# A change to a kernel

A Trainium2 kernel in raw Bass. Each change is traced through the code before it is run; then its result is given, and at the end why.

## The inputs

From the reference program:

~~~python
D_MODEL = 1024
BATCH = 1
SEQ = 256
DEPTH = 4
N_MIXERS = 3
N_A = (DEPTH + 2) // 3
N_B = (DEPTH + 1) // 3
N_C = DEPTH // 3
N_HEADS = 16
HEAD_DIM = D_MODEL // N_HEADS
D_FF = ((8 * D_MODEL // 3 + 127) // 128) * 128
ROPE_THETA = 500000.0
ROT_DIM = HEAD_DIM // 4
Q_BLOCK = 128
EPS = 1e-6
NEG = -1e30
MOBA_BLOCK = 256
MOBA_TOPK = 3
MOBA_Q_CHUNK = 32
MLA_Q_RANK = 384
MLA_KV_RANK = 256
MLA_NOPE = 64
MLA_ROPE = 32
MLA_V = 64
MLA_IN = MLA_Q_RANK + MLA_KV_RANK + MLA_ROPE
DEPTH_2 = 2
H_A = 4
DH_A = 64
W_A = H_A * 2 * DH_A
ROPE_THETA_2 = 10000.0
H_B = 8
N_B_2 = 64
W_B = H_B * N_B_2
R_W = 64
R_A = 64
R_G = 160
RWKV_LN_EPS = 64e-5
H_C = 4
DK_C = 128
DV_C = 128
W_C = H_C * DK_C
HGRN_CHUNK = 32
D_FF_2 = 2816
N_MOD = 9
P_A = 3 * W_A
P_B = 3 * W_B + R_W + R_A + R_G
P_C = 4 * W_C
P_G = 3 * D_MODEL
P_TOTAL = P_A + P_B + P_C + P_G
_drawn_inputs = setup_inputs
def setup_inputs(seed=0):
    out = dict(first_inputs(seed))
    for name, value in second_inputs(seed + 1).items():
        if name != "x":
            out[name + "_2"] = value
    return out
def setup_inputs(seed=0):
    import zlib
    import numpy as np
    out = dict(_drawn_inputs(seed))
    spreads = {}
    factors = {'norm_ffn1': 3.247,
     'norm_ffn2': 3.848,
     'mla_q_norm': 8.0,
     'mla_kv_norm': 8.0,
     'final_norm': 2.759,
     'norm_w_2': 6.021,
     'qk_norm_w_2': 22.105,
     'lambda_qk_2': 5.908,
     'subln_w_2': 200.0,
     'rwkv_w2_2': 4.087,
     'rwkv_a0_2': 8.0,
     'rwkv_k_k_2': 200.0,
     'rwkv_k_a_2': 4.399,
     'rwkv_ln_w_2': 200.0,
     'rwkv_ln_b_2': 200.0,
     'hgrn_lower_bounds_2': 8.0,
     'hgrn_norm_w_2': 37.126}
    for name, (base, spread) in spreads.items():
        noise = np.random.default_rng([zlib.crc32(name.encode()), seed]).standard_normal(out[name].shape)
        drawn = base * np.exp(spread * noise) if base else spread * noise
        out[name] = __import__('jax').numpy.asarray(drawn.astype(out[name].dtype))
    for name, factor in factors.items():
        out[name] = (out[name] * factor).astype(out[name].dtype)
    return out
~~~

## The kernel

This version passes the check below. Parts that the changes do not touch are left out, as marked.

~~~python
import math
from contextlib import ExitStack
import numpy as np
import concourse.bass as bass
from concourse import mybir
F32 = mybir.dt.float32
F32R = mybir.dt.float32r
I32 = mybir.dt.int32
ALU = mybir.AluOpType
ACT = mybir.ActivationFunctionType
AX = mybir.AxisListType
P = 128
# ... lines 13 to 15 left out
NT = SEQ // P
# ... lines 17 to 25 left out
N_PAIRS = N_HEADS // 2
# ... lines 27 to 33 left out
H_A, DH_A = 4, 64
# ... lines 35 to 45 left out
BLK = 64
# ... lines 47 to 62 left out
class Step:
    def __init__(self, s, j=None):
        self.s, self.j = s, j
    def n(self, per=1, add=0):
        fixed = per * self.s + add
        return fixed if self.j is None else fixed + self.j * (2 * per)
    def half(self, per, add=0):
        fixed = per * (self.s // 2) + add
        return fixed if self.j is None else fixed + self.j * per
    def plus(self, k):
        return Step(self.s + k, self.j)
    @property
    def odd(self):
        return self.s % 2
class Events:
    def __init__(self, sem, *names):
        self.sem, self.first, self.order = sem, {}, []
        for name, times in names:
            self.first[name] = len(self.order) + 1
            self.order += [name] * times
        self.raised = 0
    def at(self, layer, name, k=0):
        return self.sem, layer * len(self.order) + self.first[name] + k
# ... lines 86 to 89 left out
class Counts:
    def __init__(self):
        self.load = 0
# ... lines 93 to 113 left out
        self.first = 0
# ... lines 115 to 117 left out
    def dmas(self, w, per):
        first = self.first + (self.first + w.s) % 2
        fixed = DMA * (self.landed[w.odd] + per * ((w.s - first) // 2 + 1))
        return fixed if w.j is None else fixed + w.j * (DMA * per)
    def loaded(self, loads, per):
        for w in range(self.first, self.first + loads):
            self.landed[w % 2] += per
        self.load = self.first = self.first + loads
def run_steps(engine, total, head, tail, step):
    for k in range(head):
        step(k, None)
    if total > head + tail:
        with engine.Fori(0, (total - head - tail) // 2) as j:
            for k in (head, head + 1):
                step(k, j)
    for k in range(total - tail, total):
        step(k, None)
def program(nc, A, out):
    ctx = ExitStack()
    with ctx:
# ... lines 138 to 330 left out
        proj_done = sem("proj_done")
# ... lines 332 to 337 left out
        x_split, act_split = sem("x_split"), sem("act_split")
# ... lines 339 to 350 left out
        at_ev, at_prep = sem("at_ev"), sem("at_prep")
# ... lines 352 to 428 left out
        def _(pool):
# ... lines 430 to 501 left out
            def mod_part(i):
                first, last = i * MOD_TILES, (i + 1) * MOD_TILES
                pool.wait_ge(ff_act, 2 * FF_STEPS * i + 4)
                for k in range(first, last):
# ... lines 506 to 513 left out
                    if k == first and i:
                        pool.wait_ge(mod_summed, i)
                    nc.gpsimd.tensor_tensor(mod_acc[k - first], tile[:, 0], tile[:, 1],
# ... lines 517 to 569 left out
        @block.sync
        def _(sp):
            n = Counts()
            def room(st):
                if st.s >= 2:
                    sp.wait_ge(proj_done, st.n(2, -2))
            def ffn(gate, up, down, lead, after=None, small=None, pairs=None):
                def columns(f, w, d, gate=gate, up=up, dst=None, behind_ffn=True):
                    if dst is None:
                        if behind_ffn:
                            sp.wait_ge(rest_read, d.n(1, -1))
                        else:
                            room(w)
                        dst = wproj[w.odd][:, :]
                    dst = dst.rearrange("p (c n) -> p c n", c=KC)
                    for half in range(2):
                        rows = slice(half * BC, (half + 1) * BC)
                        for k, src in enumerate((gate, up)):
                            sp.dma_start(dst[:, rows, k * FFB:(k + 1) * FFB],
                                         src.rearrange("(c p) n -> p c n", p=P)[:, rows, bass.ds(f.n(FFB), FFB)]
                                         ).then_inc(f_in[d.odd][half], DMA)
                def rows(f, d):
                    if d.s >= 2:
                        sp.wait_ge(ff_down, d.n(1, -1))
                    sp.dma_start(wdown[d.odd][:], down.rearrange("(f c p) n -> f p c n", p=P, c=2)[
                        bass.ds(f.n(), 1)].rearrange("f p c n -> (f p) c n")).then_inc(d_in[d.odd], DMA)
                if lead:
                    columns(Step(0), Step(n.load), Step(n.ffn),
                            dst=early[1 - n.load % 2] if n.load else None, behind_ffn=False)
                def load(f, w, d):
                    columns(f.plus(1), w.plus(1), d.plus(1), behind_ffn=f.j is not None or f.s > 0 or not lead)
                    rows(f, d)
                    if small is not None and f.j is None and f.s == 0:
                        small()
                run_steps(sp, FF_STEPS - 1, 2, 0, lambda k, j:
                          load(Step(k, j), Step(n.load + k, j), Step(n.ffn + k, j)))
                if after is not None:
                    columns(Step(0), Step(n.load + FF_STEPS), Step(n.ffn + FF_STEPS), *after)
                if pairs is not None:
                    heads_in_halves(pairs, Step(0), Step(n.load + FF_STEPS))
                rows(Step(FF_STEPS - 1), Step(n.ffn + FF_STEPS - 1))
                n.load += FF_STEPS
# ... lines 612 to 618 stand in the diff
                        sp.dma_start(dst[:, :, s], src[:, :, s, bass.ds(i.n(P), P)]).then_inc(w_in[w.odd], DMA)
                run_steps(sp, pairs, 0, 0, lambda k, j: load(Step(k, j), Step(n.load + k, j)))
                n.load += pairs
            def heads_in_halves(w_qkv, i, w):
                room(w)
                dst = wproj[w.odd][:, 0:PAIR_COLS].rearrange("p (c s n) -> p c s n", c=KC, s=3)
                src = w_qkv.rearrange("(c p) (s n) -> p c s n", p=P, s=3)
                for half in range(2):
                    chunks = slice(half * BC, (half + 1) * BC)
                    for s in range(3):
                        sp.dma_start(dst[:, chunks, s], src[:, chunks, s, bass.ds(i.n(P), P)]
                                     ).then_inc(pair_in[w.odd][half], DMA)
            def more_heads(w_qkv):
                for k in range(1, N_PAIRS):
                    heads_in_halves(w_qkv, Step(k), Step(n.load + k))
                n.load += N_PAIRS
            def heads_mla(w_uq, w_ukv):
                def load(i, w):
                    room(w)
                    buf = wproj[w.odd]
                    sp.dma_start(buf[:, 0:576].rearrange("p (c n) -> p c n", c=3),
                                 w_uq.rearrange("(c p) n -> p c n", p=P)[:, :, bass.ds(i.n(192), 192)]
                                 ).then_inc(w_in[w.odd], DMA)
                    sp.dma_start(buf[:, 576:1088].rearrange("p (c n) -> p c n", c=2),
                                 w_ukv.rearrange("(c p) n -> p c n", p=P)[:, :, bass.ds(i.n(256), 256)]
                                 ).then_inc(w_in[w.odd], DMA)
                run_steps(sp, N_PAIRS, 0, 0, lambda k, j: load(Step(k, j), Step(n.load + k, j)))
                n.load += N_PAIRS
            def linear(w, blocks):
                kc = w.shape[0] // P
                for lo, width in blocks:
                    st = Step(n.load)
                    room(st)
                    dst = wproj[st.odd][:, 0:kc * width].rearrange("p (c n) -> p c n", c=kc)
                    src = w.rearrange("(c p) n -> p c n", p=P)
                    mid = kc // 2
                    for a, b in ((0, mid), (mid, kc)):
                        sp.dma_start(dst[:, a:b], src[:, a:b, lo:lo + width]).then_inc(w_in[st.odd], DMA)
                    n.load += 1
            def gate_block(l, b, w, lo):
                st = Step(n.load)
                if b < 2:
                    room(st)
                elif b == 2:
                    sp.wait_ge(proj_done, 2 * (st.s - 2) + 2)
                elif b == 4:
                    sp.wait_ge(*hg_o.at(l, "o", n_lv - 1))
                else:
                    last_of = {6: 2, 8: 4, 10: 8, 12: 6}
                    sp.wait_ge(hy_read, (HYB - 1) * l + (b - 2 if b % 2 else last_of[b]))
# ... lines 669 to 671 left out
                for half in range(2):
                    chunks = slice(half * kc // 2, (half + 1) * kc // 2)
                    sp.dma_start(dst[:, chunks], src[:, chunks, lo:lo + 512]).then_inc(hy_in[hybrid_landed(l, b)[0]][half], DMA)
                n.load += 1
            sp.dma_start(hid[:], A["x"].rearrange("b (t p) d -> p (b t) d", p=P)).then_inc(x_in, DMA)
# ... lines 677 to 680 left out
            def small_loads():
                def row(i, at, vector):
                    rows = vector.shape[0] // P
                    sp.dma_start(vec_row[at:at + rows, i, :],
                                 vector.rearrange("(r f) -> r f", f=P)).then_inc(rest_in, DMA)
                sp.wait_ge(ident_ready, 1)
                for l in range(DEPTH_2):
                    whole = 14 * P
                    row(1 + l, VEC_2["mu"], A["rwkv_mu_2"][l, 0:whole])
                    sp.dma_start(vec_row[VEC_2["mu"] + 14:VEC_2["mu"] + 15, 1 + l, 0:P_B - whole],
# ... lines 691 to 700 left out
                with nc.allow_non_contiguous_dma("256 positions, once"):
                    sp.dma_start(pos_i[:, :], A["positions_2"].rearrange("b (t p) -> p (b t)", p=P)).then_inc(const_in, DMA)
                sp.dma_start(grow[:, :], A["final_norm"].rearrange("(a d) -> a d", a=1).broadcast_to([P, D])).then_inc(const_in, DMA)
                sp.dma_start(freq[:, :], A["rope_freq"].rearrange("(a d) -> a d", a=1).broadcast_to([P, NROPE])).then_inc(const_in, DMA)
                sp.dma_start(qkw[:].rearrange("p a b c -> p (a b c)"), A["qk_norm_w_2"].rearrange("a b c -> (a b c)").unsqueeze(0)
                              .broadcast_to([P, DEPTH_2 * 2 * DH_A])).then_inc(const_in, DMA)
                sp.dma_start(lqk[:].rearrange("p a b c -> p (a b c)"), A["lambda_qk_2"].rearrange("a b c -> (a b c)").unsqueeze(0)
                              .broadcast_to([P, DEPTH_2 * 4 * DH_A])).then_inc(const_in, DMA)
            for l in range(DEPTH):
# ... lines 710 to 715 left out
                elif l % 3 == 1:
# ... lines 717 to 739 left out
        def _(pe):
# ... lines 741 to 761 left out
            def turn_x(t, scaled):
# ... lines 763 to 765 left out
                elif n.hidden == 0:
# ... lines 767 to 780 left out
            def project(w, t, lhsT, rhs, kc, dmas=2, mid=None, ps=None, entering=False):
                if t == 0:
                    pe.wait_ge(w_in[w.odd], n.dmas(w, dmas))
                for c in range(kc):
                    if entering and c % BC == 0:
                        x_here(t, c // BC)
                    if mid is not None and c == (kc - 2 if entering else kc // 2):
                        mid()
                    last = nc.tensor.matmul((ps or proj_ps[t])[:, 0:rhs.shape[2]], lhsT[:, c, t * P:(t + 1) * P],
                                            rhs[:, c, :], start=(c == 0), stop=(c == kc - 1))
                last.then_inc(proj_done, 1)
            def split_product(ps, lhsT, rhs, first, final):
                (a, a_lo), (b, b_lo) = lhsT, rhs
                nc.tensor.matmul(ps, rounded(a_lo), rounded(b), start=first, stop=False, skip_group_check=True)
                nc.tensor.matmul(ps, rounded(a), rounded(b_lo), start=False, stop=False, skip_group_check=True)
                return nc.tensor.matmul(ps, rounded(a), rounded(b), start=False, stop=final, skip_group_check=True)
            def ffn(scaled, then=None, rows={}, besides=None, sums=MOD_COLS):
                def gate_up(st, w, t, mid=None, entering=False):
# ... lines 799 to 804 left out
                    def products(of_x, of_w, start, stop):
                        for c in range(KC):
                            if entering and start:
                                pe.wait_ge(x_rounded, 16 * n.entries + 8 * t + 1 + c)
                            if entering and of_x == "lo" and c % BC == 0:
# ... lines 810 to 816 left out
                    if t == 0 and entering and scaled:
                        products("hi", "hi", True, False)
                        products("hi", "lo", False, False)
                        products("lo", "hi", False, True).then_inc(proj_done, 1)
                        mid()
                    elif t == 0:
                        products("hi", "hi", True, False)
                        if entering:
                            mid()
                        products("lo", "hi", False, False)
                        products("hi", "lo", False, True).then_inc(proj_done, 1)
                    else:
                        products("hi", "lo", True, False).then_inc(rest_read, 1)
                        products("hi", "hi", False, False)
                        products("lo", "hi", False, True).then_inc(proj_done, 1)
# ... lines 832 to 841 left out
                def down(st, first, final, rows=range(NT), chunks=range(2)):
                    pe.wait_ge(act_split, st.n(1, 1))
                    pe.wait_ge(rows_lo, st.n(1, 1))
                    for t in rows:
                        for c in chunks:
                            for h in range(2):
                                toks = slice((c * NT + t) * P, (c * NT + t + 1) * P)
                                outs = slice(h * 512, (h + 1) * 512)
                                last = split_product(down_ps[2 * t + h][:, :],
                                                     (actT_hi[st.odd][:, toks], actT_lo[st.odd][:, toks]),
                                                     (wdown_hi[st.odd][:, c, outs], wdown_lo[st.odd][:, c, outs]),
                                                     first and c == 0, final and c == 1)
# ... lines 854 to 857 left out
                    elif final:
                        last.then_inc(ff_half, 1)
                def step(st, w, first, row=None):
# ... lines 861 to 863 left out
                    down(st.plus(-1), first, False)
# ... lines 865 to 869 left out
                gate_up(Step(n.ffn), Step(n.load), 1, entering=True)
# ... lines 871 to 891 left out
                elif sums < MOD_COLS:
# ... lines 893 to 905 left out
            def linear(src, kc, blocks, mid=None):
                turned()
                for lo, width in blocks:
                    w = Step(n.load)
                    rhs = wproj[w.odd][:, 0:kc * width].rearrange("p (c n) -> p c n", c=kc)
                    for t in range(NT):
                        if n.lin:
                            pe.wait_ge(ln_ev, 2 * n.lin - 1 + t)
                        project(w, t, src, rhs, kc, mid=mid if t == NT - 1 and (lo, width) == blocks[-1] else None)
                    n.loaded(1, 2)
                    n.lin += 1
            def attend(kind, mid=None):
                heads_cat = kind == "mla"
                dk = MLA_QH if heads_cat else DH
                first, loads = n.pair, n.load
                pairs = N_PAIRS
                def pair_at(k):
                    return Step(first + k)
                def load_at(k):
                    return Step(loads + k)
                def free_bank(k, t):
                    if first + k >= 1:
                        pe.wait_ge(at_ev, pair_at(k).n(2, -1 + t))
                def rounded_pass(k, t, of_x, of_w):
# ... lines 930 to 948 left out
                    if closes:
                        last.then_inc(proj_done, 1)
                def project_rounded(k, t, mid=None):
                    rounded_pass(k, t, "hi", "hi")
                    if mid is not None:
                        mid()
                    rounded_pass(k, t, "lo", "hi")
                    rounded_pass(k, t, "hi", "lo")
                def project_queries(k, t):
                    w = load_at(k)
                    free_bank(k, t)
                    if t == 0:
                        pe.wait_ge(w_in[w.odd], n.dmas(w, 2))
# ... lines 962 to 965 left out
                def project_latents(k, t):
# ... lines 967 to 971 left out
                    last.then_inc(proj_done, 1)
                def qkv_of(k):
                    return qkv[k % 3]
                def turn_pair(k):
                    i = pair_at(k)
                    if kind == "sb":
                        pe.wait_ge(at_ev, i.n(2, 2))
# ... lines 979 to 988 left out
                def turn_head(k, hd):
                    i = pair_at(k)
# ... lines 991 to 1000 left out
                def scores(k):
                    i = pair_at(k)
# ... lines 1003 to 1019 left out
                def turn_probs(k, hd):
                    i = pair_at(k)
# ... lines 1022 to 1031 left out
                def values(k):
                    i = pair_at(k)
# ... lines 1034 to 1045 left out
                def out_chunks(t, chunks):
# ... lines 1047 to 1052 left out
                    for c in chunks:
                        pe.wait_ge(at_o, first + c + 1)
                        last = nc.tensor.matmul(proj_ps[t][:, :], o_all[:, c, t * P:(t + 1) * P], rhs[:, c, :],
                                                start=(c == 0), stop=(c == KC - 1), skip_group_check=True)
                    if chunks[-1] == KC - 1:
                        last.then_inc(proj_done, 1)
# ... lines 1059 to 1061 left out
                def rounded_pairs():
                    project_rounded(0, 0, mid)
# ... lines 1064 to 1072 left out
                    for k in range(pairs):
# ... lines 1074 to 1084 left out
                        elif k + 1 < pairs:
# ... lines 1086 to 1094 left out
                        elif k + 1 < pairs:
# ... lines 1096 to 1105 left out
                def latent_pairs():
# ... lines 1107 to 1114 left out
                    for k in range(pairs):
# ... lines 1116 to 1118 left out
                        elif k + 1 == pairs:
                            out_chunks(1, range(1, 5))
                        if k:
                            values(k - 1)
                        if k + 1 < pairs:
                            turn_head(k + 1, 0)
                        if k + 2 < pairs:
                            project_queries(k + 2, 1)
                        elif k + 1 < pairs:
                            out_chunks(0, range(0, 5))
                        else:
                            out_chunks(0, range(5, 6))
                            out_chunks(1, range(5, 6))
                        if k + 1 < pairs:
                            turn_head(k + 1, 1)
                        if k + 2 < pairs:
                            project_latents(k + 2, 1)
                        elif k + 1 < pairs:
                            out_chunks(1, range(0, 1))
                        turn_probs(k, 0)
                        turn_probs(k, 1)
                        if k + 1 < pairs:
                            scores(k + 1)
                if heads_cat:
                    turned()
                    latent_pairs()
                else:
                    rounded_pairs()
                out_chunks(0, range(6, 7))
                values(pairs - 1)
                out_chunks(1, range(6, 7))
                out_chunks(0, range(7, 8))
                out_chunks(1, range(7, 8))
                n.pair += pairs
                n.loaded(pairs, 2 if heads_cat else 0)
                if not heads_cat:
                    n.entries += 1
                    n.split += pairs
                if kind == "sb":
                    n.sb += pairs
                n.loaded(1, 2)
                n.lin += 1
            def attend_diff(l, mid):
                pairs, done = H_A, n.diff
# ... lines 1163 to 1174 stand in the diff
                    for s in range(2):
                        for t in range(NT):
                            at = (s * NT + t) * P
                            last = nc.tensor.transpose(turn_ps[:, at:at + P], qkv[k % 3][:, t, s * P:(s + 1) * P],
                                                       ident[:, :])
                    last.then_inc(at_turn, 1)
                def scores(k):
                    pe.wait_ge(at_turned, pair_at(k).n(1, 1))
                    for hd in range(2):
                        pe.wait_ge(at_l, pair_at(k).n(2, -1 + hd))
                        m = qkT[DH * hd:DH * (hd + 1), 0]
                        for t in range(NT):
                            last = nc.tensor.matmul(down_ps[hd][:, t * SEQ:(t + 1) * SEQ], m[:, t * P:(t + 1) * P],
                                                    m[:, SEQ:2 * SEQ], start=True, stop=True)
                        last.then_inc(at_s, 1)
                def turn_mixed(k):
                    pe.wait_ge(df_mixed, done + k + 1)
                    if k:
                        pe.wait_ge(df_copied, done + k)
                    for at, (t, kt) in enumerate(((0, 0), (1, 0), (1, 1))):
                        last = nc.tensor.transpose(down_ps[2][:, at * P:(at + 1) * P],
                                                   score[:, 0, t, kt * P:(kt + 1) * P], ident[:, :])
                    last.then_inc(df_turned, 1)
                def weigh(k):
                    pe.wait_ge(df_copied, done + k + 1)
                    pe.wait_ge(at_o, pair_at(k).n())
                    values = [qkv[k % 3][:, t, 256:384] for t in range(NT)]
                    nc.tensor.matmul(aux_ps[:, 0:P], probT[:, 0, 0:P], values[0], start=True, stop=True)
                    nc.tensor.matmul(aux_ps[:, P:SEQ], probT[:, 0, P:2 * P], values[0], start=True, stop=False)
                    nc.tensor.matmul(aux_ps[:, P:SEQ], probT[:, 0, 2 * P:3 * P], values[1], start=False,
                                     stop=True).then_inc(df_values, 1)
                def hgrn_queries(half):
                    w = Step(loads + pairs)
                    if half == 0:
                        pe.wait_ge(w_in[w.odd], DMA * (n.landed[w.odd] + 3 * pairs // 2 + 2))
                    pe.wait_ge(at_ev, pair_at(pairs - 1).n(2, 1 + half))
                    slot = wproj[w.odd][:, :].rearrange("p (c n) -> p c n", c=KC)
                    for q in range(2 * half, 2 * half + 2):
                        for c in range(KC):
                            last = nc.tensor.matmul(proj_ps[half][:, (q % 2) * SEQ:(q % 2 + 1) * SEQ],
# ... lines 1215 to 1223 stand in the diff
                scores(0)
                project_pair(2, 1)
                turn_pair(1)
                project_pair(3, 0)
                turn_mixed(0)
                scores(1)
                weigh(0)
                project_pair(3, 1)
                turn_pair(2)
                hgrn_queries(0)
                turn_mixed(1)
                scores(2)
                weigh(1)
                turn_pair(3)
                hgrn_queries(1)
                n.loaded(pairs, 3)
                n.loaded(1, 2)
                n.lin += 1
                turn_mixed(2)
                scores(3)
                weigh(2)
                low_rank = RWKV_BLOCKS[RWKV_ORDER[0]]
                project_half(low_rank, 0)
                turn_mixed(3)
                project_half(low_rank, 1)
                n.loaded(1, 2)
                n.lin += 1
                weigh(3)
                n.pair += pairs
                n.diff += pairs
            def out_proj(kc):
                n.hidden += 1
                linear(o_all, kc, WO_BLOCKS[1:], lambda: turn_x(0, False))
            def mla():
                x_here(0)
                turn_x(1, False)
                x_here(1)
                linear(xT, KC, MLA_BLOCKS)
                mod_sums(mod_ps, range(MOD_FIRST, MOD_FIRST + 6))
                pe.wait_ge(nm_scaled, n.scaled + 2)
                n.scaled += 2
                turn(5)
                attend("mla")
                out_proj(KC)
            def project_half(block, half, banks=proj_ps, free=False):
                w, width = Step(n.load), block[1]
                slot = wproj[w.odd][:, 0:KC * width].rearrange("p (c n) -> p c n", c=KC)
                if half == 0:
                    pe.wait_ge(w_in[w.odd], n.dmas(w, 2))
# ... lines 1273 to 1282 left out
                last.then_inc(proj_done, 1)
# ... lines 1284 to 1289 left out
            def mod_sums(ps, columns=range(MOD_COLS), begun=True):
# ... lines 1291 to 1298 left out
                elif columns[0] == 0 and begun:
# ... lines 1300 to 1479 left out
            def split_linear(l, b, x, w_x, kc, mid=None):
# ... lines 1481 to 1484 left out
                def products(t, of_x, of_w, start, stop):
                    for c in range(kc):
                        if t == 0 and c % (kc // 2) == 0:
# ... lines 1488 to 1490 left out
                            elif of_w == "lo":
# ... lines 1492 to 1501 left out
                products(0, "hi", "lo", False, True).then_inc(proj_done, 1)
# ... lines 1503 to 1505 left out
                if mid is not None:
                    mid()
                products(1, "lo", "hi", False, True).then_inc(proj_done, 1)
                n.loaded(1, 0)
                n.lin += 1
            def hgrn(l):
                def values(i):
# ... lines 1513 to 1515 left out
                    for t in range(NT):
                        for c in range(BC):
# ... lines 1518 to 1522 left out
                            elif t == 1:
# ... lines 1524 to 1529 left out
                for t in range(NT):
# ... lines 1531 to 1536 left out
                    last.then_inc(proj_done, 1)
# ... lines 1538 to 1618 left out
        def _(act):
            n = Counts()
            def square(t, final=False):
                if n.hidden == 0:
                    act.wait_ge(x_in, DMA)
                elif final:
# ... lines 1625 to 1661 left out
            def copy_odd(kc, gain=None, bias=None, dst=xT):
                for g in range(1, (kc + 1) // 2, 2):
                    act.wait_ge(tr_odd, n.odd + 1)
                    for c in range(2 * g, min(2 * g + 2, kc)):
# ... lines 1666 to 1668 left out
                        elif bias is None:
# ... lines 1670 to 1675 left out
            def ffn(scaled, lead, ffn_next, gain, final=False, besides={}, pairs_next=False):
                def step(k, st, w):
                    if k == FF_STEPS - 1:
                        round_rows(st)
                    for t in range(NT):
                        if k == 0:
                            round_columns(st.plus(1), w.plus(1), parts=[t])
                        act.wait_ge(proj_done, w.n(2, 1 + t))
# ... lines 1684 to 1719 left out
                run_steps(act, FF_STEPS, 3, 2, lambda k, j: step(k, Step(n.ffn + k, j), Step(n.load + k, j)))
                n.ffn += FF_STEPS
                n.load += FF_STEPS
            def evacuate(i, w, t, dst, width, scale=None):
                act.wait_ge(proj_done, w.n(2, 1 + t))
                if i.s >= 3:
                    act.wait_ge(at_pv, i.n(2, -4))
                if scale is None:
                    nc.scalar.copy(dst[:, t, 0:width], proj_ps[t][:, 0:width]).then_inc(at_ev, 1)
                else:
                    nc.scalar.activation(dst[:, t, 0:width], proj_ps[t][:, 0:width], ACT.Copy,
                                         scale=scale).then_inc(at_ev, 1)
# ... lines 1732 to 1736 left out
            def attend(kind):
                first, loads, sticks = n.pair, n.load, n.sb
                pairs = N_PAIRS
                def pair_at(k):
                    return Step(first + k)
                def evac(k, t):
                    if k < pairs:
                        evacuate(pair_at(k), Step(loads + k), t, qkv[k % 3], 448 if kind == "mla" else 384,
                                 None if kind == "mla" else rstd[:, t:t + 1])
                def copy_qk(k):
                    if k < pairs:
                        i = pair_at(k)
# ... lines 1749 to 1752 left out
                def copy_head(k, hd):
                    if k < pairs:
                        i = pair_at(k)
# ... lines 1756 to 1761 left out
                def softplus_tails(k):
                    i = pair_at(k)
# ... lines 1764 to 1776 left out
                def weights(k, hd):
                    i = pair_at(k)
# ... lines 1779 to 1786 left out
                def round_half(k, half):
                    if k < pairs:
                        round_pair(Step(n.split + k), Step(loads + k), [half])
                if kind == "sb":
                    nc.scalar.preload_act_table_set("natural_log_exp_and_others")
                evac(0, 0)
                evac(0, 1)
                if kind == "mla":
                    evac(1, 0)
                    evac(1, 1)
# ... lines 1797 to 1799 left out
                    copy_qk(0)
                    round_half(2, 0)
                for k in range(pairs):
                    if kind == "sb":
                        softplus_tails(k)
                        evac(k + 1, 0)
                        round_half(k + 2, 1)
                        evac(k + 1, 1)
                        exp_arg(k, 0)
                        exp_arg(k, 1)
                        copy_qk(k + 1)
                        copy_pt(pair_at(k), 0)
                        round_half(k + 3, 0)
                        copy_pt(pair_at(k), 1)
                    elif kind == "moba":
                        evac(k + 1, 0)
                        round_half(k + 2, 1)
                        weights(k, 0)
                        weights(k, 1)
                        evac(k + 1, 1)
                        copy_qk(k + 1)
                        copy_pt(pair_at(k), 0)
                        copy_pt(pair_at(k), 1)
                        round_half(k + 3, 0)
                    else:
                        weights(k, 0)
                        copy_head(k + 1, 0)
                        weights(k, 1)
                        copy_head(k + 1, 1)
                        evac(k + 2, 0)
                        evac(k + 2, 1)
                        copy_pt(pair_at(k), 0)
                        copy_pt(pair_at(k), 1)
                n.pair += pairs
                n.load += pairs
                if kind != "mla":
                    n.split += pairs
                if kind == "sb":
                    n.sb += pairs
            def attend_diff(l):
                pairs, done = H_A, n.diff
                first, loads = n.pair, n.load
# ... lines 1842 to 1848 stand in the diff
                def copy_qk(k):
                    act.wait_ge(at_turn, pair_at(k).n(1, 1))
                    act.wait_ge(at_s, pair_at(k).n(2))
                    nc.scalar.copy(qkT[:, 0, :], turn_ps[:, :]).then_inc(at_turned, 1)
                def weights(k):
                    for hd in range(2):
                        act.wait_ge(at_l, pair_at(k).n(2, 1 + hd))
                        if done + k:
                            act.wait_ge(df_mixed, done + k)
                        for t in range(NT):
                            scores = score[:, hd, t, 0:(t + 1) * P]
                            last = nc.scalar.activation(scores, scores, ACT.Exp, bias=negmax[:, hd, t:t + 1],
                                                        accum_out=rowsum[:, hd, t:t + 1])
                        last.then_inc(at_e, 1)
                def copy_mixed(k):
                    act.wait_ge(df_turned, done + k + 1)
                    if done + k:
                        act.wait_ge(df_values, done + k)
                    nc.scalar.copy(probT[:, 0, :], down_ps[2][:, 0:384]).then_inc(df_copied, 1)
# ... lines 1868 to 1876 stand in the diff
                evac(2, 1)
                copy_qk(1)
                copy_mixed(0)
                evac(3, 0)
                weights(1)
                evac(3, 1)
                copy_qk(2)
                keep_queries(0)
                copy_mixed(1)
                copy_qk(3)
                weights(2)
                copy_mixed(2)
                keep_queries(1)
                n.load += pairs + 1
                n.lin += 1
                weights(3)
                shift(0, 0)
                copy_mixed(3)
                shift(0, 1)
                n.pair += pairs
                n.diff += pairs
            def shift(i, half):
                b = RWKV_ORDER[i]
                act.wait_ge(proj_done, 2 * n.load + 1 + half)
                for q, dst in shift_places(b, half):
                    m = min(P, RWKV_BLOCKS[b][1] - (2 * half + q) * P)
                    at = 4 * b + 2 * half + q
                    last = nc.scalar.activation(dst[0:m], proj_ps[half][0:m, q * SEQ:(q + 1) * SEQ],
                                                ACT.Copy, scale=one_less[0:m, at:at + 1])
                last.then_inc(shift_part, 1)
                if half == 1:
                    n.load += 1
                    n.lin += 1
            def skip_linear(blocks):
                n.load += len(blocks)
                n.lin += len(blocks)
            def out_proj(kc):
                skip_linear(WO_BLOCKS)
                n.hidden += 1
            def mla():
                for b, (lo, width) in enumerate(MLA_BLOCKS):
                    for t in range(NT):
                        act.wait_ge(proj_done, 2 * n.load + 1 + t)
# ... lines 1920 to 1933 left out
            def keep(dst, banks, halves):
                for half in halves:
                    act.wait_ge(proj_done, 2 * n.load + 1 + half)
# ... lines 1937 to 1940 left out
            def rwkv(l):
# ... lines 1942 to 1965 left out
                for i in range(1, len(RWKV_ORDER)):
# ... lines 1967 to 1971 left out
                    elif i == 2:
# ... lines 1973 to 2013 left out
            def round_block(l, b, halves=range(2)):
                st = Step(n.load + b)
                kc = BC if b % 2 and b < 12 else KC
                if 2 < b < 12 and b % 2:
                    act.wait_ge(proj_done, 2 * (n.load + b - 2) + 2)
# ... lines 2019 to 2024 left out
            def hgrn(l):
# ... lines 2026 to 2040 left out
                for i, m in enumerate(LEVELS + [P]):
# ... lines 2042 to 2047 left out
                    if i == 0:
                        act.drain()
                        for t in range(NT):
                            act.wait_ge(proj_done, 2 * n.load + 1 + t)
# ... lines 2052 to 2070 left out
            def hybrid(l):
# ... lines 2072 to 2074 left out
                for b in range(0, 12, 2):
                    for t in range(NT if b else 0):
                        if t == 0:
                            act.wait_ge(ln_ev, 2 * (n.lin + b))
                        act.wait_ge(proj_done, 2 * (n.load + b) + 1 + t)
# ... lines 2080 to 2175 left out
        def _(v):
# ... lines 2177 to 2195 left out
            def take_x(t, gain, hi_parts=None, rest=True):
# ... lines 2197 to 2209 left out
                for h in (1, 0) if hi_parts else (0, 1):
# ... lines 2211 to 2225 left out
                    elif h == 1:
# ... lines 2227 to 2242 left out
            def early_columns():
                v.wait_ge(proj_done, 2 * n.load)
# ... lines 2245 to 2259 left out
            def copy_even(kc, gain=None, bias=None, dst=xT):
                for g in range(0, (kc + 1) // 2, 2):
                    v.wait_ge(tr_even, n.even + 1)
                    for c in range(2 * g, min(2 * g + 2, kc)):
# ... lines 2264 to 2266 left out
                        elif bias is None:
# ... lines 2268 to 2273 left out
            def ffn(ffn_next, then, row=None, rows={}, layer=None, behind={}, begun=None, pairs_next=False):
                scaled = row is not None
                def step(k, st, w):
                    for t in range(NT):
# ... lines 2278 to 2288 left out
                        elif t == 0 and begun != 1 and k + 1 < FF_STEPS:
# ... lines 2290 to 2305 left out
                run_steps(v, FF_STEPS, 3, 2, lambda k, j: step(k, Step(n.ffn + k, j), Step(n.load + k, j)))
# ... lines 2307 to 2311 left out
                elif not scaled:
# ... lines 2313 to 2353 left out
            def attend(kind):
                first, loads, sticks, splits = n.pair, n.load, n.sb, n.split - N_PAIRS
                pairs = N_PAIRS
                scale = MLA_QH ** -0.5 if kind == "mla" else DH ** -0.5
                def pair_at(k):
                    return Step(first + k)
                def prepare(k):
                    if k >= pairs:
                        return
                    i, buf = pair_at(k), qkv[k % 3]
                    v.wait_ge(at_ev, i.n(2, 2))
# ... lines 2365 to 2383 left out
                def logits(k):
                    if k >= pairs:
                        return
                    i = pair_at(k)
# ... lines 2388 to 2410 left out
                def normalise(k, hd):
                    v.wait_ge(at_e, pair_at(k).n(2, 1 + hd))
# ... lines 2413 to 2417 left out
                def outputs(k):
                    v.wait_ge(at_pv, pair_at(k).n(2, 2))
                    V.tensor_copy(o_all[:, k, :], aux_ps[:, 0:SEQ]).then_inc(at_o, 1)
                def rest_of(k):
                    if k < pairs:
                        rest_of_pair(Step(splits + k), Step(loads + k))
                if kind == "mla":
                    prepare(0)
                    prepare(1)
                else:
                    rest_of(1)
                    if kind == "moba":
                        prepare(0)
                logits(0)
                for k in range(pairs):
                    for hd in range(2):
                        if kind == "sb":
                            stick(k, hd)
                        else:
                            normalise(k, hd)
                    if kind == "moba":
                        prepare(k + 1)
                    if k:
                        outputs(k - 1)
                    if kind == "mla":
                        prepare(k + 2)
                    else:
                        rest_of(k + 2)
                    logits(k + 1)
                outputs(pairs - 1)
                v.wait_ge(mod_summed, n.mod + 1)
                mod_take(mod_ps, MOD_FIRST, MOD_COLS)
                n.mod += 1
                n.pair += pairs
                n.load += pairs
                if kind == "sb":
                    n.sb += pairs
            def attend_diff(layer):
                pairs, done, first = H_A, H_A * layer, n.pair
                scale = DH ** -0.5
                def pair_at(k):
                    return Step(first + k)
# ... lines 2460 to 2466 stand in the diff
                    v.drain()
                    V.tensor_reduce(heads_ss[:].rearrange("p (t m) -> p t m", t=NT), sq, AX.X,
                                    ALU.add).then_inc(head_ss, 1)
                    n.diff += 1
                def turn_heads(k):
                    x = heads_of(k)
                    v.wait_ge(head_rs, n.diff)
                    V.tensor_tensor(x, x, heads_rs[:].rearrange("p (t m) -> p t m", t=NT).unsqueeze(3)
                                    .broadcast_to([P, NT, 4, DH_A]), ALU.mult)
                    v.drain()
                    for s in range(2):
                        y = x[:, :, 2 * s:2 * s + 2]
                        V.tensor_tensor(y, y, qkw[:, layer, s, :].unsqueeze(1).unsqueeze(1)
                                        .broadcast_to([P, NT, 2, DH_A]), ALU.mult)
                    v.drain()
                    x1, x2 = x[:, :, :, 0:DH_A // 2], x[:, :, :, DH_A // 2:DH_A]
                    rotate(x1, x2, x1, x2, 4, ROT_DIM // 2 + MLA_ROPE // 2, DH_A // 2).then_inc(at_prep, 1)
                def logits(k):
                    for hd in range(2):
                        v.wait_ge(at_s, pair_at(k).n(2, 1 + hd))
                        if k:
                            v.wait_ge(df_turned, done + k)
                        s = score[:, hd].rearrange("p t k -> p (t k)")
                        V.scalar_tensor_tensor(s, down_ps[hd][:, :], scale, causal[:].rearrange("p t k -> p (t k)"),
                                               ALU.mult, ALU.add)
                        v.drain()
                        V.tensor_reduce(negmax[:, hd], score[:, hd], AX.X, ALU.max, negate=True).then_inc(at_l, 1)
                def mix(k):
                    v.wait_ge(at_e, pair_at(k).n(2, 2))
                    V.reciprocal(rinv[:], rowsum[:])
                    v.drain()
                    V.tensor_scalar(rinv[:, 1], rinv[:, 1], lam[:, layer:layer + 1], None, ALU.mult)
                    v.drain()
                    for t in range(NT):
                        second = score[:, 1, t, 0:(t + 1) * P]
                        V.tensor_scalar(second, second, rinv[:, 1, t:t + 1], None, ALU.mult)
                    v.drain()
                    for t in range(NT):
                        one, second = (score[:, m, t, 0:(t + 1) * P] for m in range(2))
                        last = V.scalar_tensor_tensor(one, one, rinv[:, 0, t:t + 1], second, ALU.mult, ALU.subtract)
                    last.then_inc(df_mixed, 1)
                def outputs(k):
# ... lines 2509 to 2559 left out
            def add_linear(blocks, then, gated=False):
                for lo, width in blocks:
                    for t in range(NT):
                        v.wait_ge(proj_done, 2 * n.load + 1 + t)
# ... lines 2564 to 2646 left out
            def rwkv(l):
# ... lines 2648 to 2663 left out
                for i in range(1, len(RWKV_ORDER)):
# ... lines 2665 to 2669 left out
                    elif i == 2:
# ... lines 2671 to 2700 left out
                first = rw_p[:, :, P + BLK - 1:P + BLK].broadcast_to([P, BC, BLK])
                V.tensor_copy(kr_in[:, :, 0, 0:BLK], kr_all[:, :, 0, P:P + BLK])
                V.tensor_copy(kr_in[:, :, 1, 0:BLK], rw_p[:, :, P:P + BLK])
                V.tensor_tensor(kr_in[:, :, 0, BLK:P], kr_all[:, :, 0, P + BLK:SEQ], first, ALU.add)
                V.tensor_tensor(kr_in[:, :, 1, BLK:P], rw_p[:, :, P + BLK:SEQ], first, ALU.add)\
# ... lines 2706 to 2877 left out
            def hybrid(l, then):
# ... lines 2879 to 2881 left out
                for i in range(3):
                    for h, (lo, width) in enumerate(WO_BLOCKS):
# ... lines 2884 to 2886 left out
                        for t in range(NT):
                            if t == 0 and b == 0:
                                v.wait_ge(first_gate_ready, l + 1)
                            elif t == 0:
# ... lines 2891 to 2894 left out
                            v.wait_ge(proj_done, 2 * n.load + 1 + t)
# ... lines 2896 to 3056 left out
MOD_TILES = DEPTH_2 * N_MOD * D // 256 // MOD_PARTS
# ... lines 3058 to 3097 left out
~~~

## The check

Each version is built for the chip and then run in the instruction-level simulator with its race detector on. The run must end, and the outputs must be finite and agree with the reference within bounds. A version can fail by a data race, a semaphore race, a deadlock, NaN or inf, wrong values, a read of memory that it has not written, or a refusal by the build. The simulator fills memory that was never written with NaN and refuses most reads of bytes that still belong to an earlier tile. The race detector takes semaphore waits and drains, with what follows from them, as order. Queue order serves between TensorE's matmuls and transposes, except in the row-tile case below; on another engine it does not order a compute instruction's write after an earlier compute instruction's read, whatever the distance. It also counts as data races, when nothing orders them, two engines on one PSUM bank and 32-partition quadrant, reads included; two matmuls from different row tiles of one tiling mode into one bank and quadrant; and two Pool instructions in which different Q7 cores both read or both write the same 16 partitions, the cores being counted from each operand's start partition. A wait on an engine's compute instruction covers its earlier compute instructions. Most reads of SBUF or PSUM bytes last written under another tensor's name are refused, padding included.

## Change 1, to the kernel above

~~~diff
--- before.py
+++ after.py
@@ -612,7 +612,10 @@
                 n.ffn += FF_STEPS
             def heads(w_qkv, pairs=N_PAIRS):
                 def load(i, w):
-                    room(w)
+                    if i.s == 2:
+                        sp.wait_ge(proj_done, 2 * n.load + 3)
+                    else:
+                        room(w)
                     dst = wproj[w.odd][:, 0:KC * 384].rearrange("p (c s n) -> p c s n", c=KC, s=3)
                     src = w_qkv.rearrange("(c p) (s n) -> p c s n", p=P, s=3)
                     for s in range(3):
@@ -1163,12 +1166,14 @@
                 first, loads = n.pair, n.load
                 def pair_at(k):
                     return Step(first + k)
-                def project_pair(k, t, mid=None):
+                def project_pair(k, t):
                     i, w = pair_at(k), Step(loads + k)
-                    if i.s >= 1:
+                    if k == 1:
+                        pe.wait_ge(at_ev, 2 * first + 1 + 2 * t)
+                    elif i.s >= 1:
                         pe.wait_ge(at_ev, i.n(2, -1 + t))
                     project(w, t, xT, wproj[w.odd][:, 0:KC * 384].rearrange("p (c n) -> p c n", c=KC), KC,
-                            dmas=3, mid=mid, entering=k == 0)
+                            dmas=3, entering=k == 0)
                 def turn_pair(k):
                     pe.wait_ge(at_prep, pair_at(k).n(1, 1 - n.sb))
                     pe.wait_ge(at_turned, pair_at(k).n())
@@ -1215,9 +1220,10 @@
                                                     slot[:, c, q * P:(q + 1) * P], xT[:, c, :], start=(c == 0),
                                                     stop=(c == KC - 1))
                     last.then_inc(proj_done, 1)
-                project_pair(0, 0, mid)
+                project_pair(0, 0)
+                project_pair(1, 0)
+                mid()
                 project_pair(0, 1)
-                project_pair(1, 0)
                 project_pair(1, 1)
                 turn_pair(0)
                 project_pair(2, 0)
@@ -1842,7 +1848,7 @@
                 def pair_at(k):
                     return Step(first + k)
                 def evac(k, t):
-                    act.wait_ge(proj_done, Step(loads + k).n(2, 1 + t))
+                    act.wait_ge(proj_done, 2 * loads + (1 + k + 2 * t if k < 2 else 1 + 2 * k + t))
                     if k >= 3:
                         act.wait_ge(df_values, done + k - 2)
                     nc.scalar.copy(qkv[k % 3][:, t, 0:384], proj_ps[t][:, 0:384]).then_inc(at_ev, 1)
@@ -1868,9 +1874,9 @@
                 def keep_queries(half):
                     act.wait_ge(proj_done, 2 * (loads + pairs) + 1 + half)
                     nc.scalar.copy(q_raw[:, half * 512:(half + 1) * 512], proj_ps[half][:, :]).then_inc(ln_ev, 1)
-                for k in range(2):
-                    evac(k, 0)
-                    evac(k, 1)
+                for t in range(NT):
+                    evac(0, t)
+                    evac(1, t)
                 copy_qk(0)
                 evac(2, 0)
                 weights(0)
@@ -2460,7 +2466,7 @@
                 def heads_of(k):
                     return qkv[k % 3][:, :, 0:256].rearrange("p t (m d) -> p t m d", d=DH_A)
                 def squares(k):
-                    v.wait_ge(at_ev, pair_at(k).n(2, 2))
+                    v.wait_ge(at_ev, pair_at(k).n(2, 2 if k else 3))
                     x = heads_of(k)
                     sq = rt[:, 0:2].rearrange("p a b -> p (a b)").rearrange("p (t m d) -> p t m d", t=NT, m=4)
                     V.tensor_tensor(sq, x, x, ALU.mult)
~~~

### Trace

1. The hunks, in diff order.
- Sync `heads.load`: when `i.s == 2` the wait is `proj_done >= 2 * n.load + 3`; otherwise `room(w)`. It guards the `wproj` slots.
- PE `project_pair`: `mid` is dropped, and for `k == 1` the wait is `at_ev >= 2 * first + 1 + 2 * t`. Banks `proj_ps[0]` and `proj_ps[1]`.
- PE opening order becomes (0,0), (1,0), `mid()`, (0,1), (1,1), by pair and token tile.
- ACT `evac`: new `proj_done` thresholds for k < 2.
- ACT opening order becomes evac(0,0), evac(1,0), evac(0,1), evac(1,1).
- DVE `squares`: for k = 0 the `at_ev` offset goes from 2 to 3.

2. `proj_done` against `evac`. Let L = 2 * loads at entry. Each `project` ends with `last.then_inc(proj_done, 1)`, so completions give (0,0) = L+1, (1,0) = L+2, (0,1) = L+3, (1,1) = L+4, (2,0) = L+5. The expression `1 + k + 2 * t` gives evac(0,0) 1, evac(1,0) 2, evac(0,1) 3, evac(1,1) 4. For k = 2, `1 + 2 * k + t` gives 5 and 6; for k = 3 it gives 7 and 8, and the later order needs checking. The next step does that.

3. After the opening, the PE code lists `project_pair(2, 0)`, then `turn_pair(0)` before it, `scores(0)`, `project_pair(2, 1)`, `turn_pair(1)`, `project_pair(3, 0)`, and later `project_pair(3, 1)`. The order is therefore (2,0), (2,1), (3,0), (3,1), with values L+5 to L+8. All thresholds match.

4. `at_ev` against bank reuse. Let E = 2 * first. ACT raises evac(0,0) = E+1, evac(1,0) = E+2, evac(0,1) = E+3, evac(1,1) = E+4. project(1,0) overwrites `proj_ps[0]` after E+1, when evac(0,0) has read it. project(0,1) waits for E, the previous attention's last evacuation. project(1,1) waits for E+3, so evac(0,1) has read bank 1. project(2,0) waits `i.n(2, -1)` = E+3, past evac(1,0) at E+2. project(2,1) waits E+4, evac(1,1). Every bank overwrite is covered.

5. DVE reads `qkv[0]` tiles 0 and 1 in `squares(0)`. It now waits `n(2, 3)` = E+3, which includes evac(0,0) and evac(0,1). For k = 1 it waits `n(2, 2)` at pair first+1, that is E+4, evac(1,1). Both are enough.

6. Operands of the moved project(1,0). It reads `xT[:, c, 0:128]`, whose arrival was waited for by project(0,0) with `entering`. Its weights are pair 1, waited for by `pe.wait_ge(w_in[w.odd], n.dmas(w, dmas))` at t = 0. project(0,1) still has `entering=True` for k = 0 and follows `mid()`.

7. Could moving `mid()` behind project(1,0) close a cycle? PE now waits for evac(0,0) before it turns the second token tile. If ACT had to copy chunks of that tile before evac(0,0), the two would block. The ACT work ahead of `attend_diff`, and the body of `turn_x`, are left out. The printed lines do not show such a dependency, so this stays undecided.

8. Weight slots. Pair k uses slot (loads + k) % 2, so pairs 0 and 2 share one slot. Pair 0's weights are last read by project(0,1), which finishes at L+3. A load of pair 2 is safe only behind L+3. Does the new branch give that?
The call below it is `run_steps(sp, pairs, 0, 0, lambda k, j: load(Step(k, j), Step(n.load + k, j)))`. With head = 0, tail = 0 and total = 4, `run_steps` runs neither the head range nor the tail range (`range(4, 4)`). It enters `if total > head + tail` and emits `Fori(0, 2)` with `for k in (head, head + 1)`, which is k = 0 and 1.
The only Steps that reach `load` have `i.s` = 0 with j, and `i.s` = 1 with j. Pair 2 is `Step(0, j)` at j = 1, where `i.s` is 0. The test `i.s == 2` is never true, so `room(w)` is emitted for every load.

9. The value that `room` waits for. `room(st)` emits `sp.wait_ge(proj_done, st.n(2, -2))`, with `n` = 2 * (n.load + 0) - 2 + j * 4. At j = 0 it is L-2, for pair 0. At j = 1 it is L+2, for pair 2. Pair 1 gives L, and pair 3 gives L+4, which is project(1,1) and correct for the other slot.
In the old order L+2 meant (0,0) and (0,1) were complete, so pair 0's slot was free. In the new order L+2 means (0,0) and (1,0) are complete. PE then runs `mid()` and project(0,1), which reads all KC = 8 chunks of pair 0's slot.
Sync meanwhile may issue three DMAs `dst[:, :, s]` into exactly those 8 * 384 columns.

10. Does another wait order the write behind project(0,1)? The loads of pair 2 come from the sync queue, whose only printed wait in `load` is `room`. Earlier `w_in` increments do not hold the DMA back. project(0,1) has t = 1, so it has no `w_in` wait, and a wait there could not protect it from an overwrite anyway. The Trainium skill's DMA page says ordering comes from waiting on the semaphore before issue, and here that wait is one increment short. The three DMAs and the matmuls of project(0,1) are unordered.

11. Does this path serve `attend_diff`? Its PE side uses `dmas=3` on `w_in` with 384-column slots in the `(c s n)` layout, which is what `heads` writes; the halves version increments `pair_in`. The call with four pairs lies in lines left out, but `pairs` is a parameter of `heads` and no other printed loader fits. For any even count the loop form is the same.

12. Weighing. The bank, evacuation and square counts all hold. The possible cycle of step 7 rests on unseen lines. The slot race follows from printed lines on each hybrid layer: pair 2's weight DMAs are released at L+2 while project(0,1) still has to read pair 0's weights. The values could also be wrong, but the race detector would meet the unordered access first. The forecast is a data race on `wproj`.

Verdict before the run: it fails with a data race (chance of passing: 4 in 100).

### Result

The version failed with a data race.

~~~text
RaceCondition: Single-core race (core 0)
READ(wproj1) without proper synchronization with prior op WRITE(wproj1) that updates wproj_in1 to 352, but this READ only waited on wproj_in1 >= 336. The prior op is SDMA packets on HWDGE queue of SP (qSPDynamicHW) engines 0,1,2,3,4,5,6,7,8,9,10,11,12,13,14,15 (#717 on engine 0).
Prior Instruction I-2342 :  SP DMACopy out=[dt.float32@wproj1_set:[[4096, 128], [384, 8], [1, 128]], R64[SP_bcreg0_lo:SP_bcreg0_hi]] in=[dt.float32@in_w_in_2_set:R[SP_tmp_2340][[8480, 128], [1085440, 8], [1, 128]], R64[SP_bcreg0_lo:SP_bcreg0_hi]] queue=qSPDynamicHW mode=Copy oob_is_err=True cce_op=AluOpType.bypass single_packet=False ant_dge_precooked=True  update:S[wproj_in1]+=16
Current Instruction I-11857 :  PE Matmult wait:S[x_split]>=55 out=[dt.float32@bank1_set:[[512, 128], [1, 384]]] in=[dt.float32@wproj1_set:[[4096, 128], [1, 384]], dt.float32@xT_set+128:[[2048, 128], [1, 128]]] start_tensor_calc=True stop_tensor_calc=False tile_size=(128, 128) tile_position=(0, 0) 
~~~

## Trying a fix

Steps 8 to 10 found it: `i.s == 2` never occurs inside `Fori`. In the message, the write to `wproj1` raises `wproj_in1` to 352; project(0,1)'s read has waited only for 336. Emitting the steps as a head gives pair 2 its `2 * n.load + 3`.

~~~diff
--- before.py
+++ after.py
@@ -621,5 +621,5 @@
                     for s in range(3):
                         sp.dma_start(dst[:, :, s], src[:, :, s, bass.ds(i.n(P), P)]).then_inc(w_in[w.odd], DMA)
-                run_steps(sp, pairs, 0, 0, lambda k, j: load(Step(k, j), Step(n.load + k, j)))
+                run_steps(sp, pairs, pairs, 0, lambda k, j: load(Step(k, j), Step(n.load + k, j)))
                 n.load += pairs
             def heads_in_halves(w_qkv, i, w):
~~~

With head equal to `pairs`, `run_steps` emits plain steps, so pair 2 has `i.s` = 2 and waits for project(0,1) at L+3. Pairs 0, 1 and 3 keep L-2, L and L+4, and the DMA counts stay the same. Project(0,1) needs no load of pair 2, so this wait closes no cycle. The remaining risk is an unseen consumer of the moved `mid()` or of the new opening order, which the first fault may have hidden. Chance of passing: 82 in 100.

The patched version passed the check.

The run confirms the repair in simulation; the patched version was not run on a chip. The patch cures the fault: with head equal to `pairs`, every step is a plain one, the branch `i.s == 2` is emitted, and pair 2's wait is exactly behind the last read of pair 0's slot. The new opening order stays whole. What is given up is the runtime loop: `heads` now emits the load once per pair.

## Why change 1 failed

The rule that decides the case is that a DMA write into a slot that another engine's compute reads needs a semaphore wait behind the slot's last read; it comes from the check, and the Trainium skill's DMA page adds that any semaphore wait for a DMA happens on the issuing sequencer before dispatch. Before the change `room` gave that wait, because (0,0) and (0,1) were the first two completions and L+2 covered both reads of pair 0. After it, L+2 covers (0,0) and (1,0).

A chip could be harmed too: in the printed code nothing holds the DMA back while PE runs `mid()`, so pair 2's weights can replace pair 0's (not run).

The trace in hindsight. The forecast was right. Step 8 decided it, and step 9 gave the released value L+2 against the needed L+3. Step 7 left a possible cycle through `mid()` open because `turn_x` and the ACT work before `attend_diff` are left out; the patched version keeps the same PE and ACT order and ends, so that doubt is settled. Step 11 inferred the `heads` call, which stands in left-out lines; the source `in_w_in_2_set` with row stride 8480, equal to `P_TOTAL`, and the register-held loop offset support it. The `proj_done`, `at_ev` and `squares` counts of steps 2 to 5 stay unchanged in the patched version.

To carry over. When a special case is keyed on a step number in a helper that may roll steps into a runtime loop, list which Python-time values the helper really passes, then recount the general wait against the new completion order.
